# A change to a kernel

A Trainium2 kernel in raw Bass. Each change is traced through the code before it is run; then its result is given, and at the end why.

## The inputs

From the reference program:

~~~python
D_MODEL = 2048
BATCH = 1
SEQ = 256
DEPTH = 1
N_MIXERS = 2
HEAD_DIM = 128
GDN_QK_HEADS = D_MODEL // HEAD_DIM
GDN_V_HEADS = 2 * GDN_QK_HEADS
GDN_CONV = 4
GDN_CHUNK = 64
GDN_DQK = GDN_QK_HEADS * HEAD_DIM
GDN_DV = GDN_V_HEADS * HEAD_DIM
GDN_CONV_CH = 2 * GDN_DQK + GDN_DV
GDN_IN = GDN_CONV_CH + GDN_DV + 2 * GDN_V_HEADS
NSA_Q_HEADS = D_MODEL // HEAD_DIM
NSA_KV_HEADS = NSA_Q_HEADS // 4
NSA_GROUP = NSA_Q_HEADS // NSA_KV_HEADS
N_BRANCH = 3
CMP_LEN = 32
CMP_STRIDE = 16
SLC_LEN = 64
SLC_TOP = 16
WINDOW = 512
NSA_QBLOCK = 64
NSA_DQ = NSA_Q_HEADS * HEAD_DIM
NSA_DKV = NSA_KV_HEADS * HEAD_DIM
NSA_IN = NSA_DQ + 6 * NSA_DKV + NSA_Q_HEADS * N_BRANCH
_FF_RAW = -(-8 * D_MODEL // 3)
D_FF = -(-_FF_RAW // 256) * 256
ROPE_THETA = 10000.0
POS_OFFSET_MAX = 32768
LN_EPS = 1e-5
NORM_EPS = 1e-6
ALPHA_DN = (2 * DEPTH) ** 0.25
BETA_DN = (8 * DEPTH) ** -0.25
CHUNK = 64
CONV_WIDTH = D_MODEL
CONV_K = 3
SSM_WIDTH = D_MODEL // 2
SSM_GROUP = 16
SSM_STATE = 64
def setup_inputs(seed=0):
    out = dict(first_inputs(seed))
    for name, value in second_inputs(seed + 1).items():
        if name != "x":
            out[name + "_2"] = value
    return out
def setup_inputs(seed=0):
    import zlib
    import numpy as np
    out = dict(_drawn_inputs(seed))
    spreads = {}
    factors = {'mod_b': 4.884,
     'ln_b': 3.617,
     'gdn_norm_w': 3.353,
     'norm_g_2': 5.887,
     'a_re_2': 64.0,
     'a_im_2': 64.0,
     'log_dt_2': 64.0,
     'b_re_2': 64.0,
     'b_im_2': 64.0,
     'c_re_2': 64.0,
     'c_im_2': 64.0,
     'b_glu_2': 200.0,
     'final_g_2': 22.039,
     'd_skip_2': 4.817,
     'w_glu_2': 7.005,
     'w_out_b_2': 4.262}
    for name, (base, spread) in spreads.items():
        noise = np.random.default_rng([zlib.crc32(name.encode()), seed]).standard_normal(out[name].shape)
        drawn = base * np.exp(spread * noise) if base else spread * noise
        out[name] = __import__('jax').numpy.asarray(drawn.astype(out[name].dtype))
    for name, factor in factors.items():
        out[name] = (out[name] * factor).astype(out[name].dtype)
    return out
~~~

## The kernel

This version passes the check below. Parts that the changes do not touch are left out, as marked.

~~~python
import math
from contextlib import ExitStack
import concourse.bass as bass
import concourse.mybir as mybir
F32 = mybir.dt.float32
F32R = mybir.dt.float32r
ALU = mybir.AluOpType
ACT = mybir.ActivationFunctionType
P = 128
T = 256
TT = T // P
D = 2048
KD = D // P
NH = 32
NQK = 16
NIT = NQK // 2
VH = 4
GQ, GK, GV, GZ, GB, GA = 0, 2048, 4096, 8192, 12288, 12320
# ... lines 19 to 26 left out
V_MODB, V_C, V_FG = 0, 96, 112
V_LNG, V_LNB, V_NG, V_CW2 = 128, 160, 192, 208
V_CW = 256
V_NW, V_BGLU, V_DSK = 512, 513, 521
# ... lines 31 to 42 left out
N_VEC = 12
NCH = 24
N_GDN = NCH * (NIT + 1)
RING = 3
# ... lines 47 to 69 left out
C_V, C_BG, C_CG, C_ZA, C_U, C_ZB, C_GA, C_GB = 0, 2048, 4096, 6144, 8192, 9216, 10240, 12288
MAGIC = 12582912.0
LN2_HI = 0.693359375
LN2_LO = math.log(2.0) - LN2_HI
# ... lines 74 to 80 stand in the diff
    ctx = ExitStack()
    with ctx:
        def sb(name, shape, dt=F32):
            return ctx.enter_context(nc.sbuf_tensor(name, shape, dt))
        def sem(name):
            return ctx.enter_context(nc.semaphore(name))
        ident = sb("ident", [P, P])
        ones = sb("ones", [P, P])
# ... lines 89 to 92 left out
        vc = sb("vc", [P, 640])
        modt = sb("modt", [P, 96])
        cst = sb("cst", [P, 4])
        sc1p = sb("sc1p", [P, KD])
        condt = sb("condt", [P, KD])
        x_at = nc.sbuf_base
        xT = sb("xT", [P, KD, T])
# ... lines 100 to 103 left out
        ARENA = 31900
        arena_at = nc.sbuf_base
        arena = sb("arena", [P, ARENA])
        at = [0]
        def take(*shape):
            n = 1
            for s in shape:
                n *= s
            v = arena[:, at[0]:at[0] + n]
            at[0] += n
            assert at[0] <= ARENA, at
            names = "abcd"[:len(shape)]
            return v.rearrange(f"p ({' '.join(names)}) -> p {' '.join(names)}",
                               **{k: s for k, s in zip(names[:-1], shape[:-1])}) if len(shape) > 1 else v
        oT = take(NH, T)
        xtok = oT[:, 0:16, :].rearrange("p a b -> p (a b)").rearrange("p (t n) -> p t n", t=TT)
# ... lines 120 to 126 stand in the diff
        qk = take(4, T)
        vT = take(VH, T)
        zT = take(VH, T)
# ... lines 130 to 138 left out
        mod_at.append(at[0])
# ... lines 140 to 146 left out
        rowm = take(2, VH, P)
        tk = take(7, NH)
        tkc = take(7, VH)
# ... lines 150 to 160 stand in the diff
        NWB = KD * 64 + 96
        wb = [nc.alloc_sbuf_tensor_at(f"wb{p}", [P, NWB], F32R, offset=arena_at + 4 * n)
              for p, n in (("h", tb_at), ("l", db_at))]
        def split(name, off, n):
            return [over(f"{name}{p}", arena_at + 4 * (off + i * n * T), n, T) for i, p in enumerate("hl")]
        ring = lambda i: wr[:, i, :].rearrange("p (k n) -> p k n", n=512)
        wraw = [ring(i) for i in range(4)]
        A1 = NH * T
        B1 = A1 + TT * D
        B2 = B1 + 8192
        o_s = [over("oh", x_at, NH, T), over("ol", arena_at, NH, T)]
# ... lines 172 to 207 left out
        wh = [over(f"wh{i}", wr_at + 4096 * (4 + i) if i < RING else arena_at + 4 * wx_at, 2, 512) for i in range(4)]
        wl = [over(f"wl{i}", wr_at + 4096 * (7 + i) if i < RING else arena_at + 4 * (wx_at + 1024), 2, 512)
# ... lines 210 to 252 left out
        fg_row = xT[:].rearrange("p k t -> p (k t)")[:, 0:D]
        def halves(bank):
            return bank[:].rearrange("p (t n) -> p t n", t=TT)
        pg = [ctx.enter_context(nc.psum_tensor(f"pg{i}", [P, 1024], F32)) for i in range(2)]
        pd = [ctx.enter_context(nc.psum_tensor(f"pd{i}", [P, 1024], F32)) for i in range(2)]
        s_vec = sem("s_vec")
        s_x = sem("s_x")
# ... lines 260 to 266 stand in the diff
        s_pk = sem("s_pk")
        s_mt = sem("s_mt")
        s_h1, s_h2, s_h3 = sem("s_h1"), sem("s_h2"), sem("s_h3")
# ... lines 270 to 275 left out
        s_acc = sem("s_acc")
# ... lines 277 to 280 left out
        s_cst = sem("s_cst")
        s_p0 = sem("s_p0")
        s_a0 = sem("s_a0")
        s_v0 = sem("s_v0")
        s_vv, s_aa, s_gg = sem("s_vv"), sem("s_aa"), sem("s_gg")
# ... lines 286 to 342 left out
            def link(ins):
                n[0] += 1
                ins.then_inc(own, 1)
                eng.wait_ge(own, n[0])
# ... lines 347 to 350 left out
        w_in = A["gdn_w_in"][0].rearrange("(k p) n -> p k n", p=P)
        mod_w = A["mod_w"][0].rearrange("(k p) n -> p k n", p=P)
        w_out = A["gdn_w_out"][0].rearrange("(k p) n -> p k n", p=P)
        w_in2 = A["w_in_2"][0].rearrange("(k p) n -> p k n", p=P)
        w_oa = A["w_out_a_2"][0].rearrange("(k p) n -> p k n", p=P)
        w_ob = A["w_out_b_2"][0].rearrange("(k p) n -> p k n", p=P)
        w_glu = A["w_glu_2"][0].rearrange("(k p) n -> p k n", p=P)
        w_o = A["w_o_2"][0].rearrange("(k p) n -> p k n", p=P)
        w_gu = A["ffn_w_gu"][0].rearrange("(k p) n -> p k n", p=P)
        w_down = A["ffn_w_down"][0].rearrange("(k p) n -> p k n", p=P)
        block = ctx.enter_context(nc.Block())
# ... lines 362 to 403 stand in the diff
                dst, k = wraw[c % 4], slice(2 * kp, 2 * kp + 2)
                if grp == 0:
                    sp.dma_start(dst[:, :, 0:256], w_in[:, k, bass.ds(g * 256 + GQ, 256)]).then_inc(s_w[c % 4], 16)
# ... lines 407 to 420 stand in the diff
                for c in range(NCH):
                    gdn_load(j + 1, c)
            for c in range(NCH):
                sp.wait_ge(s_low, NIT * NCH + (c + 1))
                g, k = c // 12, slice(2 * (c % 12), 2 * (c % 12) + 2)
                for i in range(2 if c < 8 else 1):
                    n = 256 if c < 8 else 512
                    col = 512 * g + 256 * i
                    sp.dma_start(wraw[c % 4][:, :, 256 * i:256 * i + n], w_out[:, k, col:col + n])\
                        .then_inc(s_w[c % 4], 16)
            def load(j, per, c, src):
                if isinstance(j, int) and c < 4:
                    sp.wait_ge(s_low, N_GDN + c + 1)
                sp.wait_ge(s_lc, j * per + (c + 1))
                sp.dma_start(wraw[c % 4], src).then_inc(s_w[c % 4], 16)
            def loads(j, per, c, w, first, n, cols=0):
                for t in range(n):
                    src = w[:, 2 * t:2 * t + 2, first:]
# ... lines 439 to 472 left out
            for i in range(2 * TT):
                sp.wait_ge(s_fin, i + 1)
                t, half = i // 2, slice((i % 2) * 1024, (i % 2 + 1) * 1024)
                sp.dma_start(out[0, t * P:(t + 1) * P, half], res[:, t, half]).then_inc(s_out, 16)
            sp.wait_ge(s_out, 32 * TT)
        @block.gpsimd
        def _(pool):
            link, restart = chain(pool, s_gg)
            def mod_load(base, t):
                pool.wait_ge(s_acc, base + (t - 1))
                k = t % 4
                pool.dma_start(mw[t % 2], mod_w[:, 4 * k:4 * k + 4, bass.ds(base * 128 + (t // 4) * 512, 512)])\
                    .then_inc(s_mw[t % 2], 16)
            def low(g, c):
# ... lines 487 to 498 stand in the diff
            for s, m in [(1, m1t)] + list(msk.items()):
                link(nc.gpsimd.memset(m[:], 0.0))
                nb = P // (2 * s)
# ... lines 502 to 505 left out
                link(nc.gpsimd.affine_select(out=v, in_=v, compare_op=ALU.is_ge, fill=0.0, base=-lo,
                                             pattern=[[-2 * s, nb], [0, s]], channel_multiplier=1))
                nc.gpsimd.affine_select(out=v, in_=v, compare_op=ALU.is_ge, fill=0.0, base=hi,
                                        pattern=[[2 * s, nb], [0, s]], channel_multiplier=-1).then_inc(s_cst, 1)
            def batch(it, o_low=None):
                restart()
                rows = gcT[0:NH].rearrange("p (c t) -> p c t", c=TT).unsqueeze(2).broadcast_to([NH, TT, VH, P])
                pick = ident[0:NH, bass.ds(it * VH, VH)].unsqueeze(1).unsqueeze(3).broadcast_to([NH, TT, VH, P])
                nc.gpsimd.tensor_tensor(rowm[0:NH], rows, pick, ALU.mult).then_inc(s_g, 1)
# ... lines 515 to 518 left out
                for t in range(1, 22):
# ... lines 520 to 522 left out
                    if t == 4:
                        mod_load(it * 8 + 32, 2)
                    if t >= 8 and t % 2 == 0 and t <= 16:
                        mod_load(it * 8 + 32, t // 2 - 1)
                if not o_low:
                    for t in range(RING):
                        low(it + 2, t)
            def o_low(i):
                pool.wait_ge(s_oh, i + 1)
                k = slice(4 * i, 4 * i + 4)
                flat4 = lambda x: x.rearrange("p a b -> p (a b)")
# ... lines 534 to 545 stand in the diff
            batch(NIT - 1, o_low)
            restart()
            pool.wait_ge(s_v, NIT * len(VO))
            pool.dma_start(res, A["x"][0].rearrange("(t p) n -> p t n", p=P)).then_inc(s_res, 16)
            for m in braw + craw:
                link(nc.gpsimd.memset(m, 0.0))
            with nc.allow_non_contiguous_dma("small parameters"):
                pool.dma_start(araw[0:PAIRS, 0, :], A["a_re_2"][0].rearrange("(r g) p -> r (g p)", g=2)).then_inc(s_raw, 16)
                pool.dma_start(araw[0:PAIRS, 1, :], A["a_im_2"][0].rearrange("(r g) p -> r (g p)", g=2)).then_inc(s_raw, 16)
                pool.dma_start(ldraw[0:PAIRS, :], A["log_dt_2"][0].rearrange("(r g) -> r g", g=2)).then_inc(s_raw, 16)
# ... lines 556 to 563 left out
                for c, nm in enumerate(("re", "im")):
                    for g in range(2):
                        pool.wait_ge(s_ck, 20 + 2 * c + g)
                        pool.dma_start(braw[c][64 * g:64 * g + 64, :, 16 * g:16 * g + 16],
                                       A[f"b_{nm}_2"][0].rearrange("(r g) p c -> g p r c", g=2)[g]).then_inc(s_braw, 16)
            def tables(j, q):
# ... lines 570 to 573 left out
                small = lambda e: e[:, p, :].squeeze(1).unsqueeze(1).broadcast_to([P, 16, 16])
# ... lines 575 to 583 left out
            def row_load(dst, src, sem):
                pool.dma_start(dst, src.unsqueeze(0).broadcast_to([P, D])).then_inc(sem, 16)
# ... lines 586 to 594 left out
            pool.sem_inc(s_tab, 1)
# ... lines 596 to 607 left out
            row_load(fg_row, A["final_g_2"], s_be)
        @block.tensor
        def _(pe):
# ... lines 611 to 641 stand in the diff
                first_g = isinstance(g, int) and g == 0
                grp, kp = chunk_of(g, c)
                if c == 0 and not first_g:
                    pe.wait_ge(s_zo, g)
                    pe.wait_ge(s_cd, g * 2 - 1)
                if c == 8 and not first_g:
                    pe.wait_ge(s_cd, g * 2)
                if c == 16 and not first_g:
                    pe.wait_ge(s_cd, g * 2 + 1)
                pe.wait_ge(s_low, g * NCH + (c + 5))
                bank, first, last = pg[grp % 2], kp == 0, kp == 7
                if first_g and grp == 2:
                    bank = pd[1]
                for n in range(4):
                    for k in range(2):
                        for i, (w, x) in enumerate(((wh, 0), (wh, 1), (wl, 0))):
                            m = nc.tensor.matmul(bank[:, n * T:(n + 1) * T], w[c % RING][:, k, n * P:(n + 1) * P],
                                                 h_s[x][:, 2 * kp + k, :], skip_group_check=True,
                                                 start=(first and k == 0 and i == 0 and n % 2 == 0),
                                                 stop=(last and k == 1 and i == 2))
                m.then_inc(s_pk, 1)
            def ochunk(c):
# ... lines 664 to 667 left out
                pe.wait_ge(s_low, NIT * NCH + (c + 5))
# ... lines 669 to 673 left out
                for h in range(TT):
                    for k in range(2):
                        for i, (x, w) in enumerate(((0, wh), (0, wl), (1, wh))):
                            m = nc.tensor.matmul(halves(pg[g])[:, h, :], o_s[x][:, 2 * kp + k, h * P:(h + 1) * P],
                                                 w[c % RING][:, k, :], skip_group_check=True,
                                                 start=(kp == 0 and k == 0 and i == 0), stop=False)
                m.then_inc(s_pk, 1)
            def gate_sums(c):
                for w in range(2):
                    for k in range(4 * c, 4 * c + 4):
                        for i, (a, x) in enumerate(((0, 0), (0, 1), (1, 0))):
                            m = nc.tensor.matmul(pd[0][:, 512 + w * T:512 + (w + 1) * T],
                                                 wb[a][:, k * 64 + w * NH:k * 64 + w * NH + P], h_s[x][:, k, :],
# ... lines 687 to 711 stand in the diff
                bp, bv, ba, bg = it * len(PEO), it * len(VO), it * len(AO), it * len(GO)
                def V(name): pe.wait_ge(s_v, bv + VO[name])
                def Ac(name): pe.wait_ge(s_a, ba + AO0 + AO[name])
                pe.wait_ge(s_sq1, it + 1)
                pe.wait_ge(s_v, bv)
                for n in range(2):
                    m = nc.tensor.matmul(pd[0][:, n * 512:(n + 1) * 512], ones[:], sqb[:, n * 512:(n + 1) * 512],
# ... lines 719 to 828 left out
                pe.wait_ge(s_acc, it * 8 + 40)
# ... lines 830 to 948 left out
            row_of(pd[1], 5 * KD + 8).then_inc(s_pp, 1)
# ... lines 950 to 955 left out
            group(0, 0, CK_FF, pg[0], h_s, 8, lambda t: pe.wait_ge(s_hn, 1 + t // 2))
# ... lines 957 to 965 left out
            with pe.Fori(0, 2) as j:
                for i in range(2):
                    pe.wait_ge(s_uz, j * 2 + (i + 1))
                    group(j, 16, CK_HYB + 8 * i, pg[i], h_s, 8, lambda t: pe.wait_ge(s_hn, 5 + t // 2))
# ... lines 970 to 990 left out
            pe.sem_inc(s_yp, 8)
# ... lines 992 to 1034 left out
                    pe.wait_ge(s_x3, g - 1)
                tgroup(0, 0, CK_O + 8 * g, pd[g % 2], m_s, 8,
                       (lambda t: pe.wait_ge(s_ms, t // 2 + 2)) if g == 0 else None)
        @block.scalar
# ... lines 1039 to 1056 stand in the diff
                a(wh[c % RING][:], wraw[c % 4], ACT.Copy).then_inc(s_hi, 1)
            def h_high(c):
                act.wait_ge(s_h1, c + 1)
                a(h_s[0][:, 4 * c:4 * c + 4, :].rearrange("p a b -> p (a b)"),
# ... lines 1061 to 1070 stand in the diff
                nc.scalar.preload_act_table_set("natural_log_exp_and_others")
                link(a(bT[0:NH], bT[0:NH], ACT.Exp, scale=-1.0))
# ... lines 1073 to 1079 stand in the diff
                a(tk[:, 6, :], pd[0][:, 512 + 4 * NH:512 + 5 * NH], ACT.Exp).then_inc(s_a0, 1)
            def tap(g, grp):
                if isinstance(g, int) and g == 0:
                    act.wait_ge(s_pk, 20 + 2 * grp + RING)
                else:
                    act.wait_ge(s_pk, g * NCH + (8 * (grp + 1) + RING))
                for n in range(4):
                    a(pend[:, grp * 4 + n, :], pg[grp][:, n * T:(n + 1) * T], ACT.Copy,
                      scale=cwc[:, 3, grp * 4 + n:grp * 4 + n + 1]).then_inc(s_cv, 1)
            def z_out(g):
                act.wait_ge(s_pk, g * NCH + (NCH + RING))
                a(zpend.rearrange("p a b -> p (a b)"), (pd[1] if isinstance(g, int) and g == 0 else pg[0])[:], ACT.Copy)\
                    .then_inc(s_zo, 1)
            def silus(g):
                act.wait_ge(s_cd, g * 2 + 2)
                a(qk.rearrange("p a b -> p (a b)"), pend[:, 0:4, :].rearrange("p a b -> p (a b)"), ACT.Silu).then_inc(s_qk, 1)
                a(vT.rearrange("p a b -> p (a b)"), pend[:, 4:8, :].rearrange("p a b -> p (a b)"), ACT.Silu).then_inc(s_a, 1)
            def silu_z(g):
                act.wait_ge(s_zo, g + 1)
                a(zT.rearrange("p a b -> p (a b)"), zpend.rearrange("p a b -> p (a b)"), ACT.Silu).then_inc(s_a, 1)
            def delta(it):
# ... lines 1101 to 1116 left out
                a(vtok.rearrange("p a b -> p (a b)"), pd[0][:], ACT.Copy).then_inc(s_a, 1)
# ... lines 1118 to 1124 left out
                a(Tb.rearrange("p a b -> p (a b)"), pd[1][:], ACT.Copy).then_inc(s_a, 1)
                yield
                par = 0
                for s in LEVELS:
                    PEw(f"u{s}")
                    a(Ub.rearrange("p a b -> p (a b)"), pd[par][:], ACT.Copy).then_inc(s_a, 1)
# ... lines 1131 to 1138 left out
                a(Sb.rearrange("p a b -> p (a b)"), pd[0][:, 0:512], ACT.Copy).then_inc(s_a, 1)
# ... lines 1140 to 1155 left out
                a(rstd, rstd, ACT.Exp, scale=-0.5).then_inc(s_a, 1)
                yield
            STEP_AT = (1, 3, 4, 6, 9, 11, 13, 15, 17, 19, 20, 21, 22, 23)
            act.wait_ge(s_v0, V0["cw"])
# ... lines 1160 to 1201 left out
            def high(j, per, c):
                act.wait_ge(s_w[c % 4], j * (4 * per) + (W_GDN + 16 * (c // 4 + 1)))
                act.wait_ge(s_ck, j * per + (c + 1))
                a(wh[c % 4][:], wraw[c % 4], ACT.Copy).then_inc(s_hc, 1)
# ... lines 1206 to 1213 left out
            def o_high(i):
                k = slice(4 * i, 4 * i + 4)
                a(fl(o_s[0][:, k, :]), fl(oT[:, k, :]), ACT.Copy).then_inc(s_oh, 1)
# ... lines 1217 to 1226 left out
            def ga1_out():
                act.wait_ge(s_pp, 1)
                a(ga1_row[:, 0:1024], pd[0][:], ACT.Copy, bias=1.0)
                a(ga1_row[:, 1024:D], pd[1][:], ACT.Copy, bias=1.0).then_inc(s_ap, 1)
            def prep0():
                act.wait_ge(s_pp, 2)
                a(fl(prm[:, 0:3, :]), pd[0][:, 0:3 * PAIRS], ACT.Copy).then_inc(s_ap, 1)
                act.wait_ge(s_pp, 3)
                a(BC[:, :, 3, :], pd[1][:].rearrange("p (t s) -> p t s", s=P), ACT.Copy, scale=-1.0).then_inc(s_ap, 1)
            def prep1():
                act.wait_ge(s_pp, 4)
                a(BC[:, :, 2, :], pd[0][:].rearrange("p (t s) -> p t s", s=P), ACT.Copy).then_inc(s_ap, 1)
# ... lines 1239 to 1243 left out
            def prep3():
                act.wait_ge(s_pp, 5)
                for c in range(2):
                    a(BC[:, :, c, :], pd[c][:].rearrange("p (t s) -> p t s", s=P), ACT.Copy).then_inc(s_ap, 1)
# ... lines 1248 to 1250 left out
            a(ga2_row[:, 1024:D], pd[1][:], ACT.Copy, bias=1.0).then_inc(s_ap, 1)
# ... lines 1252 to 1256 left out
            def lift(n, tmp, scale, bias):
                for c in range(4):
# ... lines 1259 to 1261 left out
                    for k in range(4):
                        kk = 4 * c + k
                        src = pd[c % 2][:, k * T:(k + 1) * T]
# ... lines 1265 to 1272 left out
            def gates(j, per, c, it):
# ... lines 1274 to 1276 left out
                a(fl(sg), pg[0][:], ACT.Silu).then_inc(s_sg, 1)
# ... lines 1278 to 1292 left out
            for sem in (s_uz, s_uz, s_za, s_gb):
                act.sem_inc(sem, 1)
            def out_u(j):
                used(j, 16, CK_HYB + 7)
                a(fl(uT[:, bass.ds(j * 4, 4), :]), pg[0][:], ACT.Copy).then_inc(s_uz, 1)
            def out_zb(j):
                used(j, 16, CK_HYB + 15)
                a(fl(zb[:, bass.ds(j * 4, 4), :]), pg[1][:], ACT.Silu).then_inc(s_uz, 1)
            with act.Fori(0, 2) as j:
                stream(j, 16, CK_HYB, 16, {7: lambda: out_u(j), 15: lambda: out_zb(j)})
            def out_v(j):
                used(j, 32, CK_MIX + 7)
                act.wait_ge(s_bg, j + 1)
                a(fl(cgb), pg[0][:], ACT.Copy).then_inc(s_cg, 1)
            def last_tap(j):
                act.wait_ge(s_vo, j + 1)
                act.wait_ge(s_ya, j + 1)
                for n in range(4):
                    col = bass.ds(j * 4 + (V_CW2 + 2 * KD + n), 1)
                    m = a(cvb[:, n, :], cgb[:, n, :], ACT.Copy, scale=vc[:, col])
                m.then_inc(s_tp, 1)
            def out_za(j):
                used(j, 32, CK_MIX + 31)
                a(fl(szb), pg[1][:], ACT.Silu).then_inc(s_za, 1)
# ... lines 1317 to 1321 left out
            def out_ga(j, per, c):
# ... lines 1323 to 1325 left out
                a(fl(gat), pg[0][:], ACT.Sigmoid).then_inc(s_gate, 1)
# ... lines 1327 to 1337 left out
            def ya_high(c):
                act.wait_ge(s_yg, 2)
                a(fl(ya_s[0][:, 4 * c:4 * c + 4, :]), fl(yaT[:, 4 * c:4 * c + 4, :]), ACT.Copy).then_inc(s_yah, 1)
# ... lines 1341 to 1357 left out
            act.sem_inc(s_sq, 1)
            act.wait_ge(s_mv, 3)
            link(a(rs[:, 0:TT], mv[:, :, 0], ACT.Ln, scale=1.0 / D, bias=cst[:, 0:1]))
            a(rs[:, 0:TT], rs[:, 0:TT], ACT.Exp, scale=-0.5).then_inc(s_rs, 1)
        @block.vector
        def _(dve):
# ... lines 1364 to 1403 stand in the diff
                for k in range(2 * half, 2 * half + 2):
                    kk = (t % 4) * 4 + k
                    dst = acc[:, (t // 4) % 2, :]
                    if kk == 0:
                        m = v.tensor_scalar(dst, mw[t % 2][:, k, :], condt[:, kk:kk + 1], None, ALU.mult)
                    else:
                        m = stt(out=dst, in0=mw[t % 2][:, k, :], scalar=condt[:, kk:kk + 1], in1=dst,
                                op0=ALU.mult, op1=ALU.add)
                    if k < 3:
                        link(m)
# ... lines 1414 to 1436 stand in the diff
                link(v.tensor_copy(cwc[:, :, 0:2], cwv[:, :, bass.ds(g * 2, 2)]))
                link(v.tensor_copy(cwc[:, :, 2:4], cwv[:, :, bass.ds(g * 2 + 16, 2)]))
                return v.tensor_copy(cwc[:, :, 4:8], cwv[:, :, bass.ds(g * 4 + 32, 4)])
            taps(0).then_inc(s_v0, 1)
            dve.wait_ge(s_a0, A0["sp"])
            gxv = lambda r: gx[0:NH, r, :]
            link(stt(out=gxv(1), in0=aT[0:NH], scalar=0.0, in1=bT[0:NH], op0=ALU.max, op1=ALU.add))
            link(v.tensor_scalar(gxv(1), gxv(1), alog[0:NH, 2:3], -1.0, ALU.mult, ALU.mult))
            link(v.memset(gxv(0), 1.0))
            for c in range(TT):
                link(v.tensor_tensor_scan(gx[0:NH, 3, c * P:(c + 1) * P], gx[0:NH, 0, c * P:(c + 1) * P],
                                          gx[0:NH, 1, c * P:(c + 1) * P], 0.0, ALU.mult, ALU.add))
            v.tensor_scalar(gx[0:NH, 0, 0:P], gx[0:NH, 3, 0:P], -1.0, gx[0:NH, 3, P - 1:P], ALU.mult, ALU.add)\
                .then_inc(s_v0, 1)
            dve.wait_ge(s_a0, A0["tok"])
            v.tensor_scalar(tk[:, 5, :], tk[:, 4, :], -1.0, None, ALU.mult).then_inc(s_v0, 1)
# ... lines 1453 to 1468 left out
            def delta(it, mods):
# ... lines 1470 to 1474 left out
                dve.wait_ge(s_v0, V0["tok"])
# ... lines 1476 to 1481 left out
                else:
                    dve.sem_inc(s_v, 1)
# ... lines 1484 to 1545 left out
            def columns(it):
                def PEw(name): dve.wait_ge(s_pe, it * len(PEO) + PEO[name])
                PEw("mod")
                v.tensor_tensor(modt[:, bass.ds(it * 8 + 32, 8)], pd[1][:, 0:8],
                                vc[:, bass.ds(it * 8 + V_MODB + 32, 8)], ALU.add).then_inc(s_v, 1)
# ... lines 1551 to 1583 left out
            def low(j, per, c):
                dve.wait_ge(s_hc, j * per + (c + 1))
                v.tensor_tensor(wl[c % 4][:], wraw[c % 4], wh[c % 4][:].bitcast(F32), ALU.subtract).then_inc(s_lc, 1)
# ... lines 1587 to 1594 left out
            dve.sem_inc(s_lc, 4)
            dve.wait_ge(s_oh, 1)
            v.tensor_tensor(fl(o_s[1][:, 0:4, :]), fl(oT[:, 0:4, :]), fl(o_s[0][:, 0:4, :]).bitcast(F32),
                            ALU.subtract).then_inc(s_osv, 1)
# ... lines 1599 to 1608 left out
            v.tensor_tensor(fl(o_s[1][:, 28:32, :]), fl(oT[:, 28:32, :]), fl(o_s[0][:, 28:32, :]).bitcast(F32),
                            ALU.subtract).then_inc(s_osv, 1)
# ... lines 1611 to 1640 left out
            def log_steps():
                dve.wait_ge(s_raw, 48)
                v.tensor_copy(araw[0:PAIRS, 2, :].rearrange("p (g q) -> p g q", g=2),
                              ldraw[0:PAIRS, :].unsqueeze(2).broadcast_to([PAIRS, 2, 64])).then_inc(s_vx, 1)
# ... lines 1645 to 1695 left out
            def powers():
# ... lines 1697 to 1715 left out
                dve.sem_inc(s_vp, 1)
# ... lines 1717 to 1761 left out
            def hidden(j, per, c, it):
# ... lines 1763 to 1765 left out
                v.tensor_tensor(fl(hgt), fl(sg), pg[1][:], ALU.mult).then_inc(s_hm, 1)
# ... lines 1767 to 1775 left out
            dve.sem_inc(s_dn, 2)
# ... lines 1777 to 1833 left out
            dve.sem_inc(s_h, 2)
            dve.sem_inc(s_yt, 2)
            for sem in (s_bg, s_ya, s_m, s_ms):
                dve.sem_inc(sem, 1)
            def out_cg(j):
                used(j, 32, CK_MIX + 15)
                dve.wait_ge(s_cg, j + 1)
                v.tensor_tensor(fl(cgb), fl(cgb), pg[1][:], ALU.mult).then_inc(s_vo, 1)
# ... lines 1842 to 1849 left out
            def out_bg(j):
                used(j, 32, CK_MIX + 23)
                v.tensor_tensor(fl(cvb), fl(cvb), pg[0][:], ALU.mult).then_inc(s_bg, 1)
# ... lines 1853 to 1905 left out
            v.tensor_reduce(mv[:, :, 0], ssq2, mybir.AxisListType.X, ALU.add).then_inc(s_mv, 1)
# ... lines 1907 to 1930 left out
~~~

## The check

Each version is built for the chip and then run in the instruction-level simulator with its race detector on. The run must end, and the outputs must be finite and agree with the reference within bounds. A version can fail by a data race, a semaphore race, a deadlock, NaN or inf, wrong values, a read of memory that it has not written, or a refusal by the build. The simulator fills memory that was never written with NaN and refuses most reads of bytes that still belong to an earlier tile.

## Change 1, to the kernel above

~~~diff
--- before.py
+++ after.py
@@ -74,7 +74,7 @@
 TURN = (6.28125, 0.0019350051879882812, 2 * math.pi - 6.28125 - 0.0019350051879882812)
 AO0 = 2
 N_CST = 1 + 4 + 1 + 1 + 7
-A0 = {"vec": 2, "cond": 3, "x3": 7, "beta": 8, "sp": 10, "tok": 13}
+A0 = {"cond": 1, "vec": 3, "x0": 4, "x3": 7, "beta": 8, "sp": 10, "tok": 13}
 V0 = {"cw": 1, "gc": 2, "tok": 3}
 MOD_SEQ = [c + 4 * i for c in range(4) for i in range(2)]
 def build(nc, A, out):
@@ -120,7 +120,6 @@
         vstage = oT[:, 16:19, :].rearrange("p a b -> p (a b)")[:, 0:640].rearrange("p (t n) -> p t n", t=5)
         mw = [take(4, 512) for _ in range(2)]
         acc = take(2, 512)
-        acc2 = mw[0][:, 0:2, :]
         mod_at = [at[0] + 2048 * i for i in range(3)]
         pend = take(8, T)
         zpend = take(VH, T)
@@ -150,11 +149,13 @@
         cwc = take(4, 8)
         ssq = take(8)
         rstd = take(8)
+        sel = rstd[:, 0:1]
         bT = take(T)
         aT = take(T)
         wba = arena[:, kg_at:kg_at + 1024]
-        wm = [arena[:, o:o + 2048].rearrange("p (k n) -> p k n", n=512) for o in mod_at]
+        wm = [arena[:, o:o + 2048].rearrange("p (k n) -> p k n", n=512) for o in mod_at] + mw
         gx = take(4, T)
+        cstage = gx[0:KD, 0, 0:P]
         alog = take(4)
         def over(name, byte, *shape):
             return nc.alloc_sbuf_tensor_at(name, [P, *shape], F32R, offset=byte)
@@ -260,7 +261,13 @@
         s_res = sem("s_res")
         s_wba = sem("s_wba")
         s_w = [sem(f"s_w{i}") for i in range(4)]
-        s_mod = [sem(f"s_mod{i}") for i in range(4)]
+        s_c = sem("s_c")
+        s_mod = [sem(f"s_mod{i}") for i in range(6)]
+        s_md = sem("s_md")
+        s_mr = sem("s_mr")
+        s_cs = sem("s_cs")
+        s_mc = sem("s_mc")
+        s_sel = sem("s_sel")
         s_mw = [sem(f"s_mw{i}") for i in range(2)]
         s_hi = sem("s_hi")
         s_low = sem("s_low")
@@ -362,42 +369,10 @@
         @block.sync
         def _(sp):
             def mod_load(t):
-                if t >= 4:
-                    sp.wait_ge(s_acc, t - 3)
+                if t >= 6:
+                    sp.wait_ge(s_md, t - 5)
                 k, ch = 4 * (t % 4), MOD_SEQ[t // 4]
-                sp.dma_start(wm[t % 4], mod_w[:, k:k + 4, ch * 512:(ch + 1) * 512]).then_inc(s_mod[t % 4], 16)
-            with nc.allow_non_contiguous_dma("small vectors"):
-                rows = []
-                def vrow(col, src):
-                    n = src.shape[0]
-                    tile, r = col // P, col % P
-                    assert r + n <= P
-                    rows.append((vstage[r:r + n, tile, :], src))
-                one = lambda a: a.rearrange("(r c) -> r c", c=P)
-                vrow(V_MODB, one(A["mod_b"][0]))
-                vrow(V_C, one(A["c"][0]))
-                vrow(V_FG, one(A["final_g_2"]))
-                vrow(V_LNG, A["ln_g"][0].rearrange("a (r c) -> (a r) c", c=P))
-                vrow(V_LNB, A["ln_b"][0].rearrange("a (r c) -> (a r) c", c=P))
-                vrow(V_NG, one(A["norm_g_2"][0]))
-                vrow(V_CW2, A["conv_w_2"][0].rearrange("a (r c) -> (a r) c", c=P))
-                cw = A["gdn_conv_w"][0].rearrange("a (r c) -> (a r) c", c=P)
-                vrow(V_CW, cw[0:P, :])
-                vrow(V_CW + P, cw[P:2 * P, :])
-                vrow(V_NW, A["gdn_norm_w"])
-                vrow(V_BGLU, one(A["b_glu_2"][0]))
-                vrow(V_DSK, A["d_skip_2"][0].rearrange("(r a) c -> r (a c)", r=8))
-                assert len(rows) == N_VEC
-                for dst, src in rows:
-                    sp.dma_start(dst, src).then_inc(s_vec, 16)
-                for t in range(4):
-                    mod_load(t)
-                sp.dma_start(xtok, A["x"][0].rearrange("(t p) n -> p t n", p=P)).then_inc(s_x, 16)
-                mod_load(4)
-                mod_load(5)
-                sp.dma_start(wba.rearrange("p (k n) -> p k n", k=KD), w_in[:, :, GB:GB + 64]).then_inc(s_wba, 16)
-                sp.dma_start(alog[0:NH, 0:1], A["gdn_a_log"].rearrange("a h -> h a")).then_inc(s_wba, 16)
-                sp.dma_start(alog[0:NH, 1:2], A["gdn_dt_bias"].rearrange("a h -> h a")).then_inc(s_wba, 16)
+                sp.dma_start(wm[t % 6], mod_w[:, k:k + 4, ch * 512:(ch + 1) * 512]).then_inc(s_mod[t % 6], 16)
             def gdn_load(g, c):
                 sp.wait_ge(s_low, g * NCH + (c + 1))
                 grp, kp = chunk_of(g, c)
@@ -407,14 +382,34 @@
                     sp.dma_start(dst[:, :, 256:512], w_in[:, k, bass.ds(g * 256 + GK, 256)]).then_inc(s_w[c % 4], 16)
                 else:
                     sp.dma_start(dst, w_in[:, k, bass.ds(g * 512 + (GV if grp == 1 else GZ), 512)]).then_inc(s_w[c % 4], 16)
-            for t in range(6, 32):
+            for t in range(9):
                 mod_load(t)
-                if 6 <= t < 12:
-                    gdn_load(0, t - 6)
-                if t >= 16 and t % 8 < 4:
-                    gdn_load(0, 6 * (t // 8) - 6 + t % 8)
-                if t >= 16 and t % 8 >= 6:
-                    gdn_load(0, 6 * (t // 8) - 8 + t % 8)
+                if t == 3:
+                    sp.dma_start(xtok, A["x"][0].rearrange("(t p) n -> p t n", p=P)).then_inc(s_x, 16)
+            for c in range(3):
+                gdn_load(0, 6 * c)
+                mod_load(8 * c + 9)
+                gdn_load(0, 6 * c + 1)
+                mod_load(8 * c + 10)
+                gdn_load(0, 6 * c + 2)
+                mod_load(8 * c + 11)
+                if c < 2:
+                    gdn_load(0, 6 * c + 3)
+                    mod_load(8 * c + 12)
+                    mod_load(8 * c + 13)
+                    gdn_load(0, 6 * c + 4)
+                    mod_load(8 * c + 14)
+                    gdn_load(0, 6 * c + 5)
+                    mod_load(8 * c + 15)
+                    mod_load(8 * c + 16)
+                else:
+                    mod_load(28)
+                    gdn_load(0, 15)
+                    mod_load(29)
+                    mod_load(30)
+                    mod_load(31)
+                    gdn_load(0, 16)
+                    gdn_load(0, 17)
             for n in range(18, NCH):
                 gdn_load(0, n)
             with sp.Fori(0, NIT - 1) as j:
@@ -487,12 +482,16 @@
                 pool.wait_ge(s_hi, g * NCH + (c + 1))
                 nc.gpsimd.tensor_tensor(wl[c % RING][:], wraw[c % 4], wh[c % RING][:].bitcast(F32), ALU.subtract)\
                     .then_inc(s_low, 1)
+            link(nc.gpsimd.memset(ident[:], 0.0))
+            nc.gpsimd.affine_select(out=ident[:], in_=ident[:], compare_op=ALU.not_equal, fill=1.0, base=0,
+                                    pattern=[[-1, P]], channel_multiplier=1).then_inc(s_cst, 1)
+            with nc.allow_non_contiguous_dma("gate weights"):
+                pool.dma_start(wba.rearrange("p (k n) -> p k n", k=KD), w_in[:, :, GB:GB + 64]).then_inc(s_wba, 16)
+                pool.dma_start(alog[0:NH, 0:1], A["gdn_a_log"].rearrange("a h -> h a")).then_inc(s_wba, 16)
+                pool.dma_start(alog[0:NH, 1:2], A["gdn_dt_bias"].rearrange("a h -> h a")).then_inc(s_wba, 16)
             nc.gpsimd.memset(ones[:], 1.0).then_inc(s_cst, 1)
             for c, v in enumerate((EPS, LN_EPS, LN_QSCALE, 1.0)):
                 nc.gpsimd.memset(cst[:, c:c + 1], v).then_inc(s_cst, 1)
-            link(nc.gpsimd.memset(ident[:], 0.0))
-            nc.gpsimd.affine_select(out=ident[:], in_=ident[:], compare_op=ALU.not_equal, fill=1.0, base=0,
-                                    pattern=[[-1, P]], channel_multiplier=1).then_inc(s_cst, 1)
             link(nc.gpsimd.memset(mneg[:], 0.0))
             nc.gpsimd.affine_select(out=mneg[:], in_=mneg[:], compare_op=ALU.is_ge, fill=BIG, base=0,
                                     pattern=[[1, P]], channel_multiplier=-1).then_inc(s_cst, 1)
@@ -534,12 +533,10 @@
                 nc.gpsimd.tensor_tensor(flat4(o_s[1][:, k, :]), flat4(oT[:, k, :]), flat4(o_s[0][:, k, :]).bitcast(F32),
                                         ALU.subtract).then_inc(s_os, 1)
             gcT = gx[:, 3, :]
-            pool.sem_inc(s_low, 4)
-            for t in range(NCH):
-                low(0, t)
+            pool.wait_ge(s_low, 4 + NCH)
             for t in range(RING):
                 low(1, t)
-            pool.wait_ge(s_p0, 13)
+            pool.wait_ge(s_md, 32)
             pool.wait_ge(s_v0, V0["tok"])
             with pool.Fori(0, NIT - 1) as j:
                 batch(j)
@@ -611,31 +608,52 @@
             def tr(dst, src):
                 n = src.shape[0]
                 return nc.tensor.transpose(dst, src, ident[0:n, 0:n])
-            pe.wait_ge(s_cst, N_CST)
+            pe.wait_ge(s_cst, 1)
+            pe.wait_ge(s_c, 16)
+            tr(pd[1][:, 0:KD], cstage).then_inc(s_p0, 1)
+            def mod_part(t):
+                s, k = t // 4, 4 * (t % 4)
+                if t % 4 == 0 and s >= 1:
+                    pe.wait_ge(s_mc, s)
+                pe.wait_ge(s_mod[t % 6], 16 * (t // 6 + 1))
+                for i in range(4):
+                    m = nc.tensor.matmul(pd[0][32 * i:32 * i + 32, 0:512], condt[:, k + i:k + i + 1].broadcast_to([P, 32]),
+                                         wm[t % 6][:, i, :], start=(k == 0), stop=(k == 12))
+                m.then_inc(s_md, 1)
+            def mod_cols(s):
+                pe.wait_ge(s_mr, s + 1)
+                for q in range(4):
+                    m = nc.tensor.matmul(pd[0][:, q:q + 1], acc[:, s % 2, q * P:(q + 1) * P], sel, start=True, stop=True)
+                m.then_inc(s_cs, 1)
+            pe.wait_ge(s_a0, A0["cond"])
+            mod_part(0)
+            mod_part(1)
             pe.wait_ge(s_vec, 16 * N_VEC)
             for t, n in enumerate(V_ROWS):
-                m = tr(pd[0][:, t * P:t * P + n], vstage[0:n, t, :])
+                dst = pd[0][:, 512 + t * P:512 + t * P + n] if t < 4 else pd[1][:, 512:512 + n]
+                m = tr(dst, vstage[0:n, t, :])
             m.then_inc(s_p0, 1)
+            mod_part(2)
+            mod_part(3)
             pe.wait_ge(s_x, 16)
             for kt in range(KD):
                 b = kt // 4
+                if kt == 8:
+                    pe.wait_ge(s_a0, A0["vec"])
                 if kt == 12:
-                    pe.wait_ge(s_a0, A0["vec"])
+                    pe.wait_ge(s_a0, A0["x0"])
                 for t in range(TT):
-                    m = tr((pg + pd[::-1])[b][:, (kt % 4) * T + t * P:(kt % 4) * T + (t + 1) * P],
+                    m = tr((pg[0], pg[1], pd[1], pg[0])[b][:, (kt % 4) * T + t * P:(kt % 4) * T + (t + 1) * P],
                            xtok[:, t, kt * P:(kt + 1) * P])
                 if kt % 4 == 3:
                     m.then_inc(s_p0, 1)
-            def mod_sums(i):
-                pe.wait_ge(s_acc, 4 * (i + 1))
-                if i == 0:
-                    pe.wait_ge(s_a0, A0["x3"])
-                for q in range(4):
-                    col = 4 * MOD_SEQ[i] + q
-                    for n, a in enumerate((acc, acc2)):
-                        m = nc.tensor.matmul(pd[0][:, col:col + 1], a[:, i % 2, q * P:(q + 1) * P],
-                                             ones[:, 0:1], start=(n == 0), stop=(n == 1))
-                m.then_inc(s_p0, 1)
+            pe.wait_ge(s_sel, 1)
+            mod_cols(0)
+            for t in range(4, 8):
+                mod_part(t)
+            mod_cols(1)
+            for t in range(8, 11):
+                mod_part(t)
             pe.sem_inc(s_pk, RING)
             pe.sem_inc(s_ck, 4)
             def gchunk(g, c):
@@ -687,25 +705,47 @@
                                                  start=(k == 0 and i == 0 and w == 0), stop=(k == KD - 1 and i == 2),
                                                  skip_group_check=True)
                 return m
-            mod_sums(0)
-            mod_sums(1)
+            pe.wait_ge(s_cst, N_CST)
             pe.wait_ge(s_wb2, 1)
             for c in range(4):
                 pe.wait_ge(s_h3, c + 1)
                 m = gate_sums(c)
                 if c == 3:
                     m.then_inc(s_p0, 1)
-                for n in range(6 * c, 6 * c + 6):
-                    if n == 22:
-                        pe.wait_ge(s_v0, V0["gc"])
-                        for t, (row, w) in enumerate(((3, 0), (3, 1), (2, 0), (2, 1), (0, 0))):
-                            m = tr(pd[0][:, 512 + t * NH:512 + (t + 1) * NH], gx[0:NH, row, w * P:(w + 1) * P])
-                        m.then_inc(s_p0, 1)
-                    gchunk(0, n)
-                    if c < 3 and n % 6 == 2:
-                        mod_sums(2 * c + 2)
-                    if c < 3 and n % 6 == 4:
-                        mod_sums(2 * c + 3)
+                gchunk(0, 6 * c)
+                if c < 3:
+                    mod_part(8 * c + 11)
+                gchunk(0, 6 * c + 1)
+                if c < 3:
+                    mod_cols(2 * c + 2)
+                if c == 2:
+                    mod_part(28)
+                    mod_part(29)
+                gchunk(0, 6 * c + 2)
+                if c < 2:
+                    mod_part(8 * c + 12)
+                    mod_part(8 * c + 13)
+                elif c == 2:
+                    mod_part(30)
+                    mod_part(31)
+                gchunk(0, 6 * c + 3)
+                if c < 2:
+                    mod_part(8 * c + 14)
+                elif c == 2:
+                    mod_cols(7)
+                else:
+                    pe.wait_ge(s_v0, V0["gc"])
+                    for t, (row, w) in enumerate(((3, 0), (3, 1), (2, 0), (2, 1), (0, 0))):
+                        m = tr(pd[0][:, 512 + t * NH:512 + (t + 1) * NH], gx[0:NH, row, w * P:(w + 1) * P])
+                    m.then_inc(s_p0, 1)
+                gchunk(0, 6 * c + 4)
+                if c < 2:
+                    mod_part(8 * c + 15)
+                gchunk(0, 6 * c + 5)
+                if c < 2:
+                    mod_cols(2 * c + 3)
+                    for t in range(8 * c + 16, 8 * c + 19):
+                        mod_part(t)
             def pdv(i):
                 return pd[i][:].rearrange("p (c h t) -> p c h t", c=TT, h=VH)
             def delta(it):
@@ -1039,18 +1079,49 @@
         def _(act):
             link, restart = chain(act, s_aa)
             a = nc.scalar.activation
+            act.dma_start(cstage, A["c"][0].rearrange("(r c) -> r c", c=P)).then_inc(s_c, 16)
+            with nc.allow_non_contiguous_dma("small vectors"):
+                rows = []
+                def vrow(col, src):
+                    n = src.shape[0]
+                    tile, r = col // P, col % P
+                    assert r + n <= P
+                    rows.append((vstage[r:r + n, tile, :], src))
+                one = lambda a: a.rearrange("(r c) -> r c", c=P)
+                vrow(V_MODB, one(A["mod_b"][0]))
+                vrow(V_C, one(A["c"][0]))
+                vrow(V_FG, one(A["final_g_2"]))
+                vrow(V_LNG, A["ln_g"][0].rearrange("a (r c) -> (a r) c", c=P))
+                vrow(V_LNB, A["ln_b"][0].rearrange("a (r c) -> (a r) c", c=P))
+                vrow(V_NG, one(A["norm_g_2"][0]))
+                vrow(V_CW2, A["conv_w_2"][0].rearrange("a (r c) -> (a r) c", c=P))
+                cw = A["gdn_conv_w"][0].rearrange("a (r c) -> (a r) c", c=P)
+                vrow(V_CW, cw[0:P, :])
+                vrow(V_CW + P, cw[P:2 * P, :])
+                vrow(V_NW, A["gdn_norm_w"])
+                vrow(V_BGLU, one(A["b_glu_2"][0]))
+                vrow(V_DSK, A["d_skip_2"][0].rearrange("(r a) c -> r (a c)", r=8))
+                assert len(rows) == N_VEC
+                for dst, src in rows:
+                    act.dma_start(dst, src).then_inc(s_vec, 16)
+            nc.scalar.preload_act_table_set("silu_and_others")
             act.wait_ge(s_p0, 1)
-            for t in range(2):
-                a(vc[:, t * 320:(t + 1) * 320], pd[0][:, t * 320:(t + 1) * 320], ACT.Copy).then_inc(s_a0, 1) if t == 0 else \
-                    a(vc[:, 320:V_DSK + 8], pd[0][:, 320:V_DSK + 8], ACT.Copy).then_inc(s_a0, 1)
-            act.wait_ge(s_a0, 2)
-            a(condt[:], vc[:, V_C:V_C + KD], ACT.Silu).then_inc(s_a0, 1)
+            a(condt[:], pd[1][:, 0:KD], ACT.Silu).then_inc(s_a0, 1)
+            act.wait_ge(s_p0, 2)
+            a(vc[:, 0:512], pd[0][:, 512:1024], ACT.Copy).then_inc(s_a0, 1)
+            a(vc[:, 512:V_DSK + 8], pd[1][:, 512:V_DSK + 8], ACT.Copy).then_inc(s_a0, 1)
+            def mod_row(s):
+                act.wait_ge(s_md, 4 * (s + 1))
+                a(acc[:, s % 2, :], pd[0][:, 0:512], ACT.Copy).then_inc(s_mr, 1)
+            mod_row(0)
             for b in range(4):
-                act.wait_ge(s_p0, 2 + b)
-                a(xT[:, 4 * b:4 * b + 4, :].rearrange("p a b -> p (a b)"), (pg + pd[::-1])[b][:], ACT.Copy).then_inc(s_a0, 1)
+                act.wait_ge(s_p0, 3 + b)
+                a(xT[:, 4 * b:4 * b + 4, :].rearrange("p a b -> p (a b)"), (pg[0], pg[1], pd[1], pg[0])[b][:], ACT.Copy)\
+                    .then_inc(s_a0, 1)
             act.wait_ge(s_wba, 48)
             a(wb[0][:, 0:1024], wba, ACT.Copy)
             a(wb[0][:, 1024:NWB], wba[:, 0:96], ACT.Copy).then_inc(s_wb1, 1)
+            mod_row(1)
             def gh(g, c):
                 act.wait_ge(s_w[c % 4], g * 128 + gdn_bytes(g, c))
                 act.wait_ge(s_pk, g * NCH + (c + 1))
@@ -1061,10 +1132,14 @@
                   xT[:, 4 * c:4 * c + 4, :].rearrange("p a b -> p (a b)"), ACT.Copy).then_inc(s_h2, 1)
             for n in range(21):
                 gh(0, n)
-                if n % 6 == 2:
+                if n % 6 == 0:
                     h_high(n // 6)
+                if n % 6 == 2 and n < 18:
+                    mod_row(2 * (n // 6) + 2)
+                if n in (5, 11, 15):
+                    mod_row(2 * (n // 6) + 3)
             def gate_logs():
-                act.wait_ge(s_p0, 14)
+                act.wait_ge(s_p0, 7)
                 a(gx[0:NH, 2, :], pd[0][0:NH, 512:512 + T], ACT.Sigmoid).then_inc(s_a0, 1)
                 link(a(aT[0:NH], pd[0][0:NH, 512 + T:1024], ACT.Identity, bias=alog[0:NH, 1:2]))
                 link(a(bT[0:NH], aT[0:NH], ACT.Abs))
@@ -1073,7 +1148,7 @@
                 a(bT[0:NH], bT[0:NH], ACT.Ln, bias=cst[0:NH, 3:4]).then_inc(s_a0, 1)
                 a(alog[0:NH, 2:3], alog[0:NH, 0:1], ACT.Exp).then_inc(s_a0, 1)
             def gate_tokens():
-                act.wait_ge(s_p0, 15)
+                act.wait_ge(s_p0, 8)
                 act.wait_ge(s_v0, V0["gc"])
                 a(tk[:, 0:4, :].rearrange("p a b -> p (a b)"), pd[0][:, 512:512 + 4 * NH], ACT.Copy).then_inc(s_a0, 1)
                 a(tk[:, 4, :], pd[0][:, 512 + NH:512 + 2 * NH], ACT.Exp).then_inc(s_a0, 1)
@@ -1364,40 +1439,31 @@
             v = nc.vector
             link, restart = chain(dve, s_vv)
             stt = v.scalar_tensor_tensor
-            def mod_first(s, hook=None):
-                for i in range(16):
-                    t, k = 4 * s + i // 4, i % 4
-                    if k == 0:
-                        dve.wait_ge(s_mod[t % 4], 16 * (t // 4 + 1))
-                    if i >= 2 and k != 1:
-                        dve.wait_ge(s_vv, 3 * t + k - 1 if k >= 2 else 3 * t)
-                    if i >= 2 and k == 1:
-                        dve.wait_ge(s_acc, t)
-                    dst = (acc, acc2)[i % 2][:, s % 2, :]
-                    scalar = condt[:, i:i + 1]
-                    if i < 2:
-                        m = v.tensor_scalar(dst, wm[t % 4][:, k, :], scalar, None, ALU.mult)
-                    else:
-                        m = stt(out=dst, in0=wm[t % 4][:, k, :], scalar=scalar, in1=dst, op0=ALU.mult, op1=ALU.add)
-                    m.then_inc(s_acc if k == 3 else s_vv, 1)
-                    if i == 3 and hook:
-                        hook()
+            def mod_column(s):
+                dve.wait_ge(s_cs, s + 1)
+                if s == 0:
+                    dve.wait_ge(s_a0, A0["vec"])
+                i = 4 * MOD_SEQ[s]
+                v.tensor_tensor(modt[:, i:i + 4], pd[0][:, 0:4], vc[:, V_MODB + i:V_MODB + i + 4], ALU.add)\
+                    .then_inc(s_mc, 1)
             def hidden_first(c):
-                dve.wait_ge(s_p0, 7 + 2 * c)
-                dve.wait_ge(s_a0, A0["x3"])
-                for i in (4 * c, KD + 4 * c):
-                    m = v.tensor_tensor(modt[:, i:i + 4], pd[0][:, i:i + 4], vc[:, V_MODB + i:V_MODB + i + 4], ALU.add)
-                m.then_inc(s_mt, 1)
-                dve.wait_ge(s_mt, 2 * c + 1)
+                dve.wait_ge(s_mc, 2 * c + 2)
                 v.tensor_scalar(sc1p[:, 4 * c:4 * c + 4], modt[:, KD + 4 * c:KD + 4 * c + 4], 1.0, None, ALU.add)\
                     .then_inc(s_mt, 1)
-                dve.wait_ge(s_mt, 2 * c + 2)
+                dve.wait_ge(s_mt, c + 1)
+                if c == 0:
+                    dve.wait_ge(s_a0, A0["x3"])
                 for k in range(4 * c, 4 * c + 4):
                     m = v.tensor_scalar(xT[:, k, :], xT[:, k, :], sc1p[:, k:k + 1], modt[:, k:k + 1], ALU.mult, ALU.add)
                 m.then_inc(s_h1, 1)
+            def hidden_low(c):
                 dve.wait_ge(s_h2, c + 1)
                 x4, h4, l4 = (b[:, 4 * c:4 * c + 4, :].rearrange("p a b -> p (a b)") for b in (xT, h_s[0], h_s[1]))
                 v.tensor_tensor(l4, x4, h4.bitcast(F32), ALU.subtract).then_inc(s_h3, 1)
+            def first_low(n):
+                dve.wait_ge(s_hi, n + 1)
+                v.tensor_tensor(wl[n % RING][:], wraw[n % 4], wh[n % RING][:].bitcast(F32), ALU.subtract)\
+                    .then_inc(s_low, 1)
             def mod_half(base, t, half):
                 if half == 0:
                     dve.wait_ge(s_mw[t % 2], base * 8 + (16 * (t // 2 + 1) - 8 * 32))
@@ -1414,23 +1480,38 @@
                 if half == 1:
                     m.then_inc(s_acc, 1)
                     dve.wait_ge(s_acc, base + t + 1)
-            dve.wait_ge(s_a0, A0["cond"])
             def gate_weights():
                 dve.wait_ge(s_wb1, 1)
                 v.tensor_tensor(wb[1][:, 0:1024], wba, wb[0][:, 0:1024].bitcast(F32), ALU.subtract)
                 v.tensor_tensor(wb[1][:, 1024:NWB], wba[:, 0:96], wb[0][:, 1024:NWB].bitcast(F32), ALU.subtract)\
                     .then_inc(s_wb2, 1)
-            for i in range(8):
-                if i >= 2:
-                    dve.wait_ge(s_p0, 6 + i - 2)
-                hook = None
-                if i == 1:
-                    hook = gate_weights
-                elif i and i % 2 == 0:
-                    hook = lambda i=i: hidden_first(i // 2 - 1)
-                mod_first(i, hook)
-            hidden_first(3)
-            dve.wait_ge(s_vv, 96)
+            dve.sem_inc(s_low, 4)
+            dve.sem_inc(s_acc, 32)
+            dve.wait_ge(s_cst, 1)
+            v.tensor_reduce(sel, ident[:].rearrange("p (a b) -> p a b", b=32)[:, :, 0], mybir.AxisListType.X, ALU.add)\
+                .then_inc(s_sel, 1)
+            mod_column(0)
+            gate_weights()
+            mod_column(1)
+            for c in range(4):
+                hidden_first(c)
+                first_low(6 * c if c < 3 else 17)
+                hidden_low(c)
+                if c < 3:
+                    first_low(6 * c + 1)
+                    first_low(6 * c + 2)
+                    mod_column(2 * c + 2)
+                    first_low(6 * c + 3)
+                    if c < 2:
+                        first_low(6 * c + 4)
+                        first_low(6 * c + 5)
+                    else:
+                        first_low(16)
+                    mod_column(2 * c + 3)
+                else:
+                    for n in range(18, NCH):
+                        first_low(n)
+            dve.wait_ge(s_cst, N_CST)
             restart()
             cwv = vc[:, V_CW:V_CW + 256].rearrange("p (a t) -> p a t", a=4)
             def taps(g):
~~~

### Trace

1. Inventory in diff order.
- A0 is renumbered: cond 1, vec 3, x0 4, x3 7.
- `acc2` goes. `sel` aliases `rstd[:, 0:1]`, `cstage` aliases gx row 0, and `wm` grows to six slots with `mw`.
- New semaphores: s_c, s_mod[6], s_md, s_mr, s_cs, s_mc, s_sel.
- SP: small vectors and wba leave this queue; mod_load and gdn_load are re-interleaved.
- Pool: ident comes first, wba and alog DMAs are added, `low(0, t)` is removed, and waits on s_low 28 and s_md 32 are added.
- PE: cstage transpose, `mod_part` and `mod_cols` in pd[0] bank 0, vector transposes in the second banks of pd[0] and pd[1], and a new chunk interleave.
- ACT: vector DMAs, `mod_row`, a moved `h_high`, and s_p0 waits of 7 and 8.
- DVE: `mod_column`, `hidden_low`, `first_low` (taken over from Pool), sem_inc of s_low and s_acc, and `sel`.

2. Do the six wm slots recycle safely? `mod_load(t)` waits `s_md >= t - 5`, so part t-6 is done. For t=6 it needs s_md 1, and for t=31 it needs 26. Part t waits `16 * (t // 6 + 1)`: t=0 gives 16, t=17 gives 48, t=31 gives 96, one load in flight per semaphore. Slots 4 and 5 are `mw`, which Pool reloads only after `pool.wait_ge(s_md, 32)`. Closed.

3. Are the PSUM groups of `mod_part` sound? Matmul i writes partitions 32i to 32i+31, one quadrant each, with start only at k == 0. The PSUM page of the Trainium skill gives has_written clearing per bank and quadrant, so the four open groups do not clear each other. Each quadrant holds 32 equal rows. `sel` sums ident columns 0, 32, 64 and 96, giving 1 at those partitions, so `mod_cols` adds the four partial sums. Values are right.

4. Is bank 0 of pd[0] ever touched by two engines at once? `mod_row(s)` waits s_md 4(s+1). `mod_cols(s)` waits s_mr s+1. `mod_column(s)` waits s_cs s+1. Part 4(s+1) waits s_mc s+1. The ring is closed for s=0, 3 and 7, and it also protects `acc[s % 2]`. gate_sums and the vector transposes use bank 1, and the ACT copy of the latter is covered by the vec wait at kt == 8.

5. s_p0 and s_a0 counts. PE increments s_p0 for cstage 1, vectors 2, x blocks 3 to 6, gates 7, tokens 8, which match the ACT waits. ACT increments s_a0 for condt 1, vc 3, xT 4 to 7, sigmoid 8, logs 10, tokens 13. These agree with A0. pg[0] is reused at kt == 12 after x0.

6. Which parts does PE run? 0 to 10 in the prologue; c=0 runs 11 to 18; c=1 runs 19 to 26; c=2 runs 27 to 31. That is each of the 32 once. SP loads them in ascending order, and gdn chunks 0 to 17 once each.

7. Middle trip, c=2. Part 27 follows chunk 12, and mod_row(6), after gh 14, needs s_md 28. mod_cols(6) follows chunk 13, and DVE has already done first_low 14. mod_part(31) comes before chunk 15, mod_row(7) after gh 15, and mod_cols(7) after chunk 15. DVE runs first_low 15, then 16, then mod_column(7). gh 16 needs only s_pk 17, that is chunk 13 done. No cycle so far.

8. s_low ownership. DVE adds 4, then 24. Pool starts its own increments only after `pool.wait_ge(s_low, 4 + NCH)`. No wait can be met by mixed increments, provided that 28 is reached.

9. Is 28 reached? The last DVE trip, c=3, runs `hidden_first(3)`, `first_low(17)`, `hidden_low(3)`, then `for n in range(18, NCH): first_low(n)`. For n = 21, `dve.wait_ge(s_hi, n + 1)` demands s_hi >= 22. Increments come from `gh`, whose last line is the Copy with `.then_inc(s_hi, 1)`. ACT runs `for n in range(21): gh(0, n)`, giving 21 increments, for n = 0 to 20.

10. Where is gh(0, 21)? After that loop the printed ACT code has only the definitions gate_logs, gate_tokens, tap, z_out, silus, silu_z and delta, then STEP_AT, then `act.wait_ge(s_v0, V0["cw"])` with cw = 1. The omitted lines before this wait lie inside the body of `delta`, a generator. So gh(0, 21) can only come after the wait.

11. Who raises s_v0 to 1? `taps(0).then_inc(s_v0, 1)` on DVE, which stands after the c loop, the s_cst wait and restart. It is thus behind first_low(21), (22) and (23). In the earlier version these subtractions were Pool's `low(0, t)`, so DVE reached `taps(0)` without them.

12. Trace of the stop. DVE finishes first_low(20), and s_low = 4 + 21 = 25. PE runs gchunk 20, which needs 25, then gchunk 21 waits for 26. DVE waits for s_hi 22 with s_hi = 21. ACT waits for s_v0 1 with s_v0 = 0. Pool waits for s_low 28. SP may issue loads up to chunk 23 (needs s_low 24), which helps nobody. Each waits on the other: ACT on taps(0), DVE on gh(0, 21).

13. Could another increment of s_hi rescue it? Pool's own `low` and `first_low` both wait for exactly index plus one, so an unseen head start would have broken the pairing of wl with its high part in the passing version. No printed line offers one.

14. Remaining places. `s_cst >= 1` is met by the ident affine_select, now Pool's first increment. The s_mt total falls from 8 to 4; waits on it in omitted lines cannot be checked. `cst` reaches ACT through PE's N_CST wait and s_p0 7.

15. Weighing: steps 2 to 8 show a sound modulation path with no race found ahead of the stop. The ACT and DVE cycle in steps 9 to 12 does not depend on timing and comes before any output. The forecast is a deadlock at chunk 21.

Verdict before the run: it deadlocks (chance of passing: 3 in 100).

### Result

The version deadlocked.

~~~text
DeadlockException: Deadlock detected!
simulate(): machine quiescent with 43 timeline(s) still parked — deadlock:
  core 0 I-11807: parked on SemWait { wait: SyncWait { sync_type: semaphore, id: 144, ant_name: Some("s_v0"), wait_mode: sem_ge_imm, wait_value: Some(1), wait_reg: None }, receive_overhead_ns: 4 }
  core 0 I-13867: parked on SemWait { wait: SyncWait { sync_type: semaphore, id: 122, ant_name: Some("s_hi"), wait_mode: sem_ge_imm, wait_value: Some(22), wait_reg: None }, receive_overhead_ns: 7 }
  core 0 I-16149: parked on SemWait { wait: SyncWait { sync_type: semaphore, id: 123, ant_name: Some("s_low"), wait_mode: sem_ge_reg, wait_value: None, wait_reg: Some("SP_tmp_213") }, receive_overhead_ns: 0 }
  core 0 I-1618: parked on SemWait { wait: SyncWait { sync_type: semaphore, id: 123, ant_name: Some("s_low"), wait_mode: sem_ge_imm, wait_value: Some(28), wait_reg: None }, receive_overhead_ns: 8 }
  core 0 I-3178: parked on SemWait { wait: SyncWait { sync_type: semaphore, id: 123, ant_name: Some("s_low"), wait_mode: sem_ge_imm, wait_value: Some(26), wait_reg: None }, receive_overhead_ns: 29 }
[cut]
~~~

## Trying a fix

Steps 9 to 12 found this: `s_v0` 1 is the scalar engine's wait, `s_hi` 22 is `first_low(21)`, `s_low` 26 is `gchunk(0, 21)` and 28 is Pool's; the register-held SP value is not shown and the message is cut. The last three subtractions need an engine that does not produce `taps(0)`: Pool, as before, whatever the left-out scalar order.

~~~diff
--- before.py
+++ after.py
@@ -534,5 +534,7 @@
                                         ALU.subtract).then_inc(s_os, 1)
             gcT = gx[:, 3, :]
-            pool.wait_ge(s_low, 4 + NCH)
+            pool.wait_ge(s_low, 4 + 21)
+            for t in range(21, NCH):
+                low(0, t)
             for t in range(RING):
                 low(1, t)
@@ -1510,5 +1512,5 @@
                     mod_column(2 * c + 3)
                 else:
-                    for n in range(18, NCH):
+                    for n in range(18, 21):
                         first_low(n)
             dve.wait_ge(s_cst, N_CST)
~~~

The vector engine now reaches `taps(0)` after `first_low(20)`, so `s_v0` rises and the scalar engine can go on to chunk 21. `s_low` still totals 28: 4 plus 21 plus 3, and Pool's increments follow its wait for 25, so buffer reuse stays ordered. The remaining risk is a second fault the stop hid: left-out waits on `s_mt` or `s_p0`, whose counts changed. A pass is more likely than not. Chance of passing: 74 in 100.

The patched version passed the check.

The run confirms that chunks 21 to 23 no longer stop the program and that the hidden second fault feared in the forecast did not appear; the patched version was not run on a chip. It cures the fault without added order beyond the handover wait `pool.wait_ge(s_low, 4 + 21)`. It gives up a part of the change: three of the 24 subtractions stay with Pool. Issuing `taps(0)` earlier on VectorE is another place to mend, not run, so the try's "need an engine that does not produce `taps(0)`" is too strict. Its "whatever the left-out scalar order" is too wide: where the scalar engine issues `gh(0, 21)` to `gh(0, 23)` stands in left-out lines, and the pass bears the patch out for that order alone.

## Why change 1 failed

The rule comes from the code: each engine passes its waits in program order, so an increment that stands behind a wait cannot help to meet it. Before the change Pool did these subtractions, and VectorE reached `taps(0)` without them. The Trainium skill's page "Debugging Trainium Hangs" lists unsatisfiable waits as a cause, so a chip would hang too (not run).

The trace in hindsight. The forecast before the run of the change was right, for the real cause. Steps 9 to 12 decided it.

Step 12 is false in "SP may issue loads up to chunk 23": `gdn_load(1, 0)` waits for 24 + 0 + 1 = 25, which s_low reaches, so that load can issue too. SP then parks on 26 for `gdn_load(1, 1)`, likely the message's wait with a register value.

Step 7 is false in "gh 16 needs only s_pk 17": `gh` also waits on `s_w` for the chunk's load. Its "DVE has already done first_low 14" holds only as VectorE's program order before `mod_column(6)`; `mod_cols(6)` waits for `s_mr` 7, which does not order it after `first_low(14)`. Neither point touches the cycle.

Step 13 partly inferred that no unseen increment of s_hi exists; the wait parked on 22 settles that no such increment came in time. The s_mt doubt of step 14 is settled by the patched version: it keeps the same printed s_mt increments and ran to its end.

To carry over. When work moves from one engine's queue to another's, compare the last index it waits for with what the producer issues before its own next wait, and check whether the increment meeting that wait now stands behind the moved work.
